# A change to a kernel

A Trainium2 kernel in raw Bass. Each change is traced through the code before it is run; then its result is given, and at the end why.

## The inputs

From the reference program:

~~~python
D_MODEL = 1024
BATCH = 1
SEQ = 512
DEPTH = 4
N_MIXERS = 3
EPS = 1e-6
CHUNK = 128
A_WIDTH = 2 * D_MODEL
A_GROUPS = 8
A_GROUP_DIM = A_WIDTH // A_GROUPS
HEAD_DIM = 128
B_HEADS = D_MODEL // HEAD_DIM
B_PATTERNS = ((128, 1), (512, 4), (2048, 16))
N_B_GROUPS = len(B_PATTERNS)
B_WIDTH = B_HEADS * HEAD_DIM
B_IN_WIDTH = 3 * N_B_GROUPS * B_WIDTH + B_WIDTH
ROPE_DIM = HEAD_DIM // 4
ROPE_THETA = 500000.0
POOL_SIZES = (2, 4, 8, 16)
N_POOL = len(POOL_SIZES)
C_WIDTH = 2 * D_MODEL
C_GROUP = C_WIDTH // N_POOL
N_A = (DEPTH + 2) // 3
N_B = (DEPTH + 1) // 3
N_C = DEPTH // 3
DEPTH_2 = 2
GRID_W = 64
CTX_LEN = 256
N_LAYERS_A = (DEPTH_2 + 2) // N_MIXERS
N_LAYERS_B = (DEPTH_2 + 1) // N_MIXERS
N_LAYERS_C = DEPTH_2 // N_MIXERS
N_MOD = 6
HEAD_DIM_2 = 64
N_HEADS = D_MODEL // (2 * HEAD_DIM_2)
V_HEAD_DIM = 2 * HEAD_DIM_2
Q_BLOCK = 128
ROPE_THETA_2 = 10000.0
D_FF = 4 * D_MODEL
HYENA_EMB_DIM = 33
HYENA_FILTER_ORDER = 64
HYENA_SHORT_WIDTH = 3
CONV_WIDTH = 31
def setup_inputs(seed=0):
    out = dict(first_inputs(seed))
    for name, value in second_inputs(seed + 1).items():
        if name != "x":
            out[name + "_2"] = value
    return out
def setup_inputs(seed=0):
    import zlib
    import numpy as np
    out = dict(_drawn_inputs(seed))
    spreads = {}
    factors = {'b_q_gain': 7.577,
     'b_k_gain': 6.677,
     'norm_mix_pre_2': 3.272,
     'norm_mix_post_2': 4.014,
     'norm_mlp_pre_2': 3.641,
     'norm_mlp_post_2': 4.183,
     'attn_lambda_2': 8.0,
     'attn_subln_2': 7.015,
     'hy_b_in_2': 5.621,
     'hy_b_short_2': 6.767,
     'hy_filt_freq_2': 5.085,
     'hy_b_out_2': 8.0}
    for name, (base, spread) in spreads.items():
        noise = np.random.default_rng([zlib.crc32(name.encode()), seed]).standard_normal(out[name].shape)
        drawn = base * np.exp(spread * noise) if base else spread * noise
        out[name] = jnp.asarray(drawn.astype(out[name].dtype))
    for name, factor in factors.items():
        out[name] = (out[name] * factor).astype(out[name].dtype)
    return out
~~~

## The kernel

This version passes the check below. Parts that the changes do not touch are left out, as marked.

~~~python
from contextlib import ExitStack
import numpy as np
import concourse.bass as bass
from concourse import mybir
F32 = mybir.dt.float32
F32R = mybir.dt.float32r
BF16 = mybir.dt.bfloat16
ALU = mybir.AluOpType
ACT = mybir.ActivationFunctionType
AX = mybir.AxisListType
P = 128
S = 512
D = 1024
KD = D // P
TT = S // P
# ... lines 16 to 50 left out
class Signal:
    def __init__(self, sem, step, counted):
        self.sem, self.step, self.counted = sem, step, counted
        self.n, self.at = 0, {}
    def did(self, *event):
        self.n += self.step
        self.at[event] = self.n
        return self.sem, self.step
    def also(self, *event):
        self.at[event] = self.n
    def of(self, *event):
        return self.sem, (self.counted[event] if self.counted is not None else 1)
# ... lines 63 to 65 left out
    def then_inc(self, *a):
        return self
    def wait_ge(self, *a):
        return self
    def sem_inc(self, *a):
        return self
    def matmul(self, *a, **k):
        return self
# ... lines 74 to 89 left out
def panels_of(I):
    src, at = [], {}
    def add(w, k0, n0, *name):
        at[name] = len(src)
# ... lines 94 to 98 left out
        for half in range(2):
# ... lines 100 to 110 left out
    mixer_a("A0", 0)
# ... lines 112 to 136 left out
    mlp("M0", 0)
# ... lines 138 to 141 left out
    mlp("M1", 1)
    return src, at
def setting(nc, ctx, I):
    E = Env()
# ... lines 146 to 150 left out
    E.x = sb("x", [P, KD, S])
    E.Yh, E.Yl = phase(("Yh", [P, KD, S], F32R), ("Yl", [P, KD, S], F32R))
    _, E.hdX = phase(("overYl7", [P, 2 * KD - 1, S], F32), ("hdX", [64, S], F32))
    E.fY, = phase(("fY", [P, 2 * KD, S], F32))
    E.wtH, _, E.pwH = phase(("wtH", [P, TT, 512], F32), ("overY1", [P, TT, S], F32), ("pwH", [P, 4, S], F32))
    sb("overY", [P, 2 * KD, S])
    E.Wr, = phase(("Wr", [P, SLOTS, 2048], F32))
    E.Wl = sb("Wl", [P, SLOTS, 2048], F32R)
    E.Wh = sb("Wh", [P, SLOTS, 2048], F32R)
    E.ones, E.ident = sb("ones", [P, P]), sb("ident", [P, P])
    E.PK = sb("PK", [P, NCOL])
    E.mod = sb("mod", [P, 112])
    E.GC = sb("GC", [P, 2, 5, KD])
    E.sc2 = sb("sc2", [P, KD, 2])
    E.eps = sb("eps", [P, 2])
    E.acc = sb("acc", [P, S])
    E.rc = sb("rc", [P, 2, TT])
    E.rs = sb("rs", [P, 2, S])
    E.sq = sb("sq", [P, 2, S])
    E.tmp = sb("tmp", [P, 4, S])
    E.ps = [ctx.enter_context(nc.psum_tensor(f"ps{b}", [P, S], F32)) for b in range(4)]
    E.psx = ctx.enter_context(nc.psum_tensor("psx", [P, 4, S], F32))
    E.psf = E.psx[:].rearrange("p b n -> p (b n)")
    E.tmpf = E.tmp[:].rearrange("p b n -> p (b n)")
    E.kspec = nc.dram_tensor("kspec", (2, TT, P, D), F32).ap()
    sb("line", [P, 16])
    with ExitStack() as over:
        E.Ah, E.Al = sb("Ah", [P, KD, S], F32R, over), sb("Al", [P, KD, S], F32R, over)
        E.stage, E.rows = phase(("stage", [P, TT, D], F32), ("rows", [P, 4, P], F32))
        E.vA, E.wsT, E.bA, E.szA, E.modw, E.macc, E.ssA, E.vst = phase(
            ("vA", [P, TT, AW], F32), ("wsT", [P, 8, P], F32), ("bA", [P, 8, P], F32), ("szA", [P, 2, S], F32),
            ("modw", [P, 2, 2, 512], F32), ("macc", [P, 512], F32), ("ssA", [P, 16], F32), ("vst", [P, 2, S], F32))
        E.QB, E.KB, E.VB, E.maskB, E.PB, E.ropeB, E.stB = phase(
            ("QB", [P, 3, 2, S], F32), ("KB", [P, 3, 2, S], F32), ("VB", [P, 3, TT, 256], F32),
            ("maskB", [P, 27 * P], BF16), ("PB", [P, 2304], F32), ("ropeB", [32, 2, S], F32),
            ("stB", [P, TT, 4], F32))
        E.xcC, E.s0C, E.s1C, E.Ch, E.Cl, E.szC, E.cntC = phase(
            ("xcC", [P, 2, S + 16], F32), ("s0C", [P, S + 16], F32), ("s1C", [P, S + 16], F32),
            ("Ch", [P, 4, S], F32R), ("Cl", [P, 4, S], F32R), ("szC", [P, 4, S], F32), ("cntC", [P, 4, S], F32))
        (E.QD1, E.KD1, E.VD1, E.QD0, E.KD0, E.VD0, E.Uh, E.Ul, E.PD, E.ropeD, E.stD, E.colF) = phase(
            ("QD1", [P, 2, S], F32), ("KD1", [P, 2, NK], F32), ("VD1", [P, TT + CT, 256], F32),
            ("QD0", [P, 2, S], F32), ("KD0", [P, 2, NK], F32), ("VD0", [P, TT + CT, 256], F32),
            ("Uh", [P, KD, CTX], F32R), ("Ul", [P, KD, CTX], F32R), ("PD", [P, 2, NK], F32),
            ("ropeD", [P, 2, S], F32), ("stD", [P, 24], F32), ("colF", [P, 16], F32))
        E.cst, E.xctx, E.csq, E.zF, E.kF, E.aF, E.hdF, E.w1F, E.w2F = phase(
            ("cst", [P, CT, D], F32), ("xctx", [P, KD, CTX], F32), ("csq", [P, 4, CTX], F32), ("zF", [33, S], F32),
            ("kF", [64, S], F32), ("aF", [64, S], F32), ("hdF", [64, 2, S], F32), ("w1F", [33, 64], F32), ("w2F", [64, 2, 64], F32))
        _, E.hsF, E.tabF = phase(("overD1", [P, 8, S], F32), ("hsF", [P, 2, 2, TT, 512], F32), ("tabF", [P, 2, TT, 256], F32))
        E.yt, = phase(("yt", [P, KD, S], F32))
        E.x0H, E.wH, _, E.uH = phase(("x0H", [P, KD, S], F32), ("wH", [P, KD, S], F32), ("over1", [P, 2, TT, 512], F32),
                                     ("uH", [P, 2, S + 2], F32))
    E.dlF, E.woF, E.decF, E.kcF = phase(("dlF", [P, D], F32), ("woF", [64, 2 * D], F32), ("decF", [P, 2, S], F32), ("kcF", [P, 2, 2, 512], F32))
    E.leave, = phase(("leave", [P, TT, D], F32))
    E.kS11, _, E.tabI, _, E.tabH, E.kS10, _, E.soH = phase(
        ("kS11", [P, 2, 2, 512], F32), ("overAh", [P, TT, S], F32), ("tabI", [P, 2, 2, 512], F32), ("over0", [P, TT + 2 * KD, S], F32),
        ("tabH", [P, 2, TT, 256], F32), ("kS10", [P, 2, 2, 512], F32), ("overu", [P, TT, 512], F32), ("soH", [P, 512], F32))
    _, E.sumH = phase(("over00", [P, 4 * KD + TT, S], F32), ("sumH", [P, 4, S], F32))
    E.kS0 = E.fY[:].rearrange("p (w h f) n -> p w h f n", w=2, h=2)[:, :, 1, :, :]
    E.p1D = E.rs[:].rearrange("p a n -> p (a n)")[:, 0:NK]
    E.wsr = E.vst[:].rearrange("p a n -> p (a n)").rearrange("p (g n) -> p g n", g=8)
    E.QD, E.KD, E.VD = (E.QD0, E.QD1), (E.KD0, E.KD1), (E.VD0, E.VD1)
    E.lamD = E.PD[:, 0, 0:256].rearrange("p (a n) -> p a n", a=4)
    E.panels, E.at = panels_of(I)
    E.I = I
# ... lines 215 to 229 left out
def shift(E, l, c, k, ctx=False):
# ... lines 231 to 233 left out
    E.signals = {n: Signal(s, step, counted and counted[n]) for n, (s, step) in sems.items()}
    E.T, E.X, E.HI, E.LO, E.A, E.V, E.G = (E.signals[n] for n in ("tile", "aux", "hi", "lo", "act", "dve", "pool"))
    E.RAW = [E.signals[f"raw{s}"] for s in range(SLOTS)]
    E.MODW = [E.signals["modw0"], E.signals["modw1"]]
    E.STK = [E.signals[f"stk{n}"] for n in range(4)]
# ... lines 239 to 256 left out
def pool_program(E, pool):
    A, V, G, HI, LO, X = E.A, E.V, E.G, E.HI, E.LO, E.X
    x, tmp = E.x, E.tmp
# ... lines 260 to 270 left out
    def norm(L, hi, lo, cols=S):
        for k in range(1, KD, 2):
            pool.wait_ge(*A.of("nh", L, k))
            pool.tensor_tensor(lo[:, k, :], tmp[:, k % 4, 0:cols], hi[:, k, :].bitcast(F32), ALU.subtract).then_inc(*G.did("h", L, k))
# ... lines 275 to 284 left out
        for half in range(2):
# ... lines 286 to 326 left out
    def post(L, half=None):
# ... lines 328 to 331 left out
        if half is not None:
# ... lines 333 to 342 left out
    def attention():
        norm("D", E.Ah, E.Al)
        norm("U", E.Uh, E.Ul, CTX)
# ... lines 346 to 348 left out
        for half in range(2):
# ... lines 350 to 356 left out
    def mlp(L, half=None):
        norm(L, E.Ah, E.Al)
        for iq in range(4):
            for n in range(4):
                ahead(L, "i", iq, n)
                if L == "M0" and iq + n == 0:
# ... lines 363 to 384 left out
            pool.tensor_tensor(t, sums[:, 3, :], ks, ALU.mult).then_inc(*G.did("H", "mr", half, fi))
            pool.tensor_tensor(mi, sums[:, 2, :], ks, ALU.mult).then_inc(*G.did())
            pool.tensor_tensor(u, sums[:, 3, :], kc, ALU.mult).then_inc(*G.did("H", "mi", half, fi))
# ... lines 388 to 390 left out
            pool.tensor_tensor(mi, mi, u, ALU.add).then_inc(*G.did("H", "mirror", half, fi))
# ... lines 392 to 406 left out
    mixer_a("A0")
    G.also("end", "A0")
    mixer_b()
    G.also("end", "B")
    mixer_c()
    G.also("end", "C")
    mixer_a("A3")
    G.also("end", "A3")
    attention()
    G.also("end", "D")
    mlp("M0", 1)
    G.also("end", "M0")
    hyena()
# ... lines 420 to 426 stand in the diff
    def into(b):
        if b in emptied:
            pe.wait_ge(*emptied[b])
    def begin(*name):
        pe.wait_ge(*LO.of(E.at[name]))
        return E.at[name]
    def used(p):
        T.also("used", p)
    def mm3(o, ah, al, bh, bl, first, last):
        pe.matmul(o, ah, bh, start=first, stop=False)
# ... lines 437 to 440 left out
    def tile_f(p, n, hi, lo, b, event, emptied_by, ready=None, kt=KD, cols=S):
        into(b)
        for k in range(kt):
            if ready:
                pe.wait_ge(*ready(k))
            m = mm3(bank[b][:, 0:cols], part(E.Wh, p, k, n * P, n * P + P, kt), part(E.Wl, p, k, n * P, n * P + P, kt),
                    hi[:, k, :], lo[:, k, :], k == 0, k == kt - 1)
        m.then_inc(*T.did(*event))
        emptied[b] = emptied_by
    def tile_t(p, pair, hi, lo, b, event, emptied_by, ready=None):
        into(b)
# ... lines 452 to 457 left out
        m.then_inc(*T.did(*event))
        emptied[b] = emptied_by
    def first_f(L, p, banks, events, emptied_by):
        for b in banks:
            into(b)
        for k in range(KD):
# ... lines 464 to 468 left out
            for f, b in enumerate(banks):
                m = pe.matmul(bank[b], part(E.Wh, p, k, f * P, f * P + P, KD), Al[:, k, :], start=False, stop=(k == KD - 1))
                if k == KD - 1:
                    m.then_inc(*T.did(*events[f]))
                    emptied[b] = emptied_by[f]
    def first_t(L, p):
        for t in range(TT):
            into(t)
        for k in range(KD):
            pe.wait_ge(*A.of("nh", L, k))
            for t in range(TT):
                for W in (E.Wh, E.Wl):
                    pe.matmul(bank[t][:, 0:256], Ah[:, k, t * P:(t + 1) * P], part(W, p, k, 0, 256, KD), start=(k == 0 and W is E.Wh), stop=False)
# ... lines 482 to 486 left out
        for t in range(TT):
            emptied[t] = V.of(L, "v", 0, t // 2)
# ... lines 489 to 492 left out
    def awake(n):
        into(5)
        for _ in range(n):
            pe.matmul(bank[5][:, 0:P], ident[:], ones[:], start=True, stop=True)
    def rms_sum(src, o, event, cols=S):
        for t in range(cols // P):
            m = pe.matmul(o[:, t:t + 1], src[:, t * P:(t + 1) * P], ones[:, 0:1], start=True, stop=True)
        m.then_inc(*X.did(*event))
    def rms_spread(o, event):
        for t in range(TT):
            m = pe.matmul(o[:, t * P:(t + 1) * P], rc[:, 0, t:t + 1].to_broadcast([P, P]), ident[:], start=True, stop=True)
        m.then_inc(*X.did(*event))
    def norm_sums(L, before):
        into(6)
        awake(10)
        pe.wait_ge(*V.of("acc", before))
        rms_sum(E.acc, psx[:, 2, :], ("rsum", L))
        emptied[6] = A.of("rsq", L)
        into(7)
        awake(3)
        pe.wait_ge(*V.of("rinv", L))
# ... lines 514 to 521 stand in the diff
                context(n)
            p = begin(L, "o", half, n)
            for f in range(2):
                c = 2 * n + f
                tile_f(p, f, Yh, Yl, c % 4, (L, "o", half, c), V.of(L, "o", half, c), y_ready(L, half) if c < 2 else None)
            used(p)
    def preamble():
        pe.wait_ge(*E.signals["ld_x"].of(TT - 1))
        pe.wait_ge(*E.signals["ld_ident"].of())
        pe.wait_ge(*V.of("ones"))
        for k in range(KD):
            b = k % 4
            into(b)
            for t in range(TT):
                m = pe.transpose(bank[b][:, t * P:(t + 1) * P], E.stage[:, t, k * P:(k + 1) * P], ident[:])
            m.then_inc(*X.did("x_t", k))
            emptied[b] = V.of("x", k)
            if k:
                pe.wait_ge(*A.of("xsq", k - 1))
                square_sum(k - 1, ("xss", k - 1))
        pe.wait_ge(*A.of("xsq", KD - 1))
        square_sum(KD - 1, ("summed", "A0"))
        emptied[6] = A.of("rsq", "A0")
        pe.wait_ge(*E.signals["ld_rows"].of(sum(len(p) for p in PACKS) - 1))
        off = 0
        for n, p in enumerate(PACKS):
            r = sum(c for _, c in p)
            m = pe.transpose(psx[:, 0, off:off + r], E.rows[0:r, n, :], ident[0:r, 0:r])
# ... lines 550 to 556 stand in the diff
        def mod_sum(nb):
            whos = (0, 1) if j == 0 and nb < 4 else (0,)
            if nb == 0:
                into(5)
            for who in whos:
                pe.wait_ge(*V.of("mac", L, nb, who))
                t = E.szA[:, 0, :] if who else E.macc[:]
                for r in range(4):
                    c = nb * 4 + 64 * who + r
                    m = pe.matmul(psx[:, 1, c:c + 1], t[:, r * P:(r + 1) * P], ones[:, 0:1], start=True, stop=True)
                m.then_inc(*X.did("modsum", L, nb, who))
# ... lines 568 to 578 left out
        for g in range(8):
            b = 2 + g // 4
            into(4 + b)
            m = pe.transpose(psx[:, b, (g % 4) * P:(g % 4) * P + P], E.wsr[:, g, :], ident[:])
            if g % 4 == 3:
                m.then_inc(*X.did(L, "wsT", g // 4))
                emptied[4 + b] = V.of(L, "wsT", g // 4)
        for half in range(2):
            for q in range(4 * half, 4 * half + 4):
# ... lines 588 to 593 left out
                for f in range(2):
                    into(4 + 2 * f)
# ... lines 596 to 599 left out
                    emptied[4 + 2 * f] = V.of(L, "mixr", q, f)
# ... lines 601 to 605 left out
            if half:
                T.also("h_end", L)
                emptied[5] = V.of("mod", L)
            out(L, half)
    def mixer_b():
        QB, KB, VB, PB = E.QB, E.KB, E.VB, E.PB
        turn = (7, 2, 3)
        norm_sums("B", "A0")
        def ssq(i, t):
            r = t % 2
            into(6 + r)
            pe.wait_ge(*A.of("B", "sq", i, t))
            pe.matmul(psx[:, 2 + r, :], ones[:], sq[:, r, :], start=True, stop=True).then_inc(*X.did("B", "ssq", i, t))
            emptied[6 + r] = A.of("B", "sqrt", i, t)
        def scores(i, u):
            hh, j = B_UNITS[u]
            for b in (4, 5, 6):
                into(b)
# ... lines 624 to 632 left out
            for pos, g, t, c in runs:
                m = pe.matmul(psf[:, pos * P:(pos + c) * P], QB[:, g, hh, j * P:(j + 1) * P], KB[:, g, hh, t * P:(t + c) * P],
                              start=True, stop=True)
            m.then_inc(*X.did("B", "s", i, u))
            for b in (4, 5, 6):
                emptied[b] = V.of("B", "sc", i, u)
        def flip(i, n):
# ... lines 640 to 642 left out
            into(b)
            pe.wait_ge(*V.of("B", "pn", i, u))
            for r in range(w):
                m = pe.transpose(bank[b][:, r * P:(r + 1) * P], PB[:, po + r * P:po + (r + 1) * P], ident[:])
            m.then_inc(*X.did("B", "flip", i, n))
            X.also("B", "flipped", i, u)
            emptied[b] = (A if n % 2 else V).of("B", "fe", i, n)
        def values(i, n):
# ... lines 651 to 653 left out
            if q0 == 0 and u % TT == 0:
                into(hh)
# ... lines 656 to 661 left out
            if q0 + 4 >= len(bl) and u % TT == TT - 1:
                emptied[hh] = V.of("B", "yz", i, hh)
# ... lines 664 to 725 left out
    def context(n):
# ... lines 727 to 729 left out
        if n < 3:
            into(7)
# ... lines 732 to 735 left out
            emptied[7] = V.of("F", "a", n)
        if n < 2:
            for pair in (2 * n, 2 * n + 1):
                b = 4 + 2 * (pair % 2)
                into(b)
                for k in (2 * pair, 2 * pair + 1):
                    for t in range(CT):
                        m = pe.transpose(bank[b][:, k % 2 * CTX + t * P:k % 2 * CTX + (t + 1) * P], E.cst[:, t, k * P:(k + 1) * P], ident[:])
                m.then_inc(*X.did("U", "ct", pair))
                emptied[b] = V.of("U", "cx", pair)
        if n in (1, 2):
            if n == 1:
                into(5)
            for k in range(4 * n - 4, 4 * n):
                pe.wait_ge(*A.of("U", "csq", k))
                pe.matmul(psx[:, 1, 0:CTX], ones[:], E.csq[:, k % 4, :], start=(k == 0), stop=(k == KD - 1)).then_inc(
                    *X.did(*(("U", "css", k) if k < KD - 1 else ("summed", "U"))))
            emptied[5] = A.of("rsq", "U")
    def beside(half, n, e):
# ... lines 755 to 761 stand in the diff
                pe.wait_ge(*E.signals["ld_t"].of(1))
        into(b)
        for k in (2 * e, 2 * e + 1):
            m = pe.matmul(bank[b], E.tabF[:, w, k, fi * P:(fi + 1) * P], E.hsF[:, half, w, k, :], start=(k == 2 * e), stop=(k == 2 * e + 1))
        m.then_inc(*X.did("F", "k", half, fi, w, e))
        emptied[b] = A.of("F", "odd" if e else "even", half, fi, w)
    def post(L, last, half=None):
        beside(half, 0, 0)
        into(7)
        if half is None:
            awake(10)
        pe.wait_ge(*V.of("acc", L))
        rms_sum(E.acc, psx[:, 3, :], ("rsum2", L))
        if half is None:
            awake(3)
        pe.wait_ge(*V.of("rinv2", L))
        rms_spread(psx[:, 3, :], ("spread2", L))
        emptied[7] = V.of("pt", L, 6)
        if last:
# ... lines 781 to 795 stand in the diff
        def tile(i, s):
            b = d_bank(i, s)
            if s < 2:
                p = begin("D", "q", i)
                tile_f(p, s, Ah, Al, b, ("D", "q", i, s), A.of("D", "q", i, s))
                if s == 1:
                    used(p)
            elif s in (2, 4):
                f = s // 2 - 1
                p = begin("D", "k", i)
                tile_f(p, f, Ah, Al, b, ("D", "kl", i, f), A.of("D", "kl", i, f))
                if f and i:
                    used(p)
            elif s == 3:
                p = begin("D", "k", i)
                into(b)
                for f in range(2):
                    for k in range(KD):
                        if i + f == 0:
                            pe.wait_ge(*h_ready("U")(k))
# ... lines 816 to 818 left out
                emptied[b] = V.of("D", "kc", i)
# ... lines 820 to 825 left out
                tile_t(p, pair, hi, lo, b, ("D", "v", i, u), V.of("D", "v", i, u))
                if u == 2:
                    used(p)
        def scores(g):
            i, h, j = g // 8, g // TT % 2, g % TT
            for b in (4, 5, 6, 7):
                into(b)
# ... lines 833 to 835 left out
            for k0, k1 in ((0, S), (S, NK)):
                for r in range(2):
                    m = pe.matmul(psf[:, 2 * S * r + k0:2 * S * r + k1], q[64 * r:64 * r + 64, h, j * P:(j + 1) * P], k[64 * r:64 * r + 64, h, k0:k1], start=True, stop=True)
                    if k0:
                        m.then_inc(*X.did("D", "s", g))
            emptied[4] = emptied[5] = A.of("D", "exp", g, 0)
            emptied[6] = emptied[7] = A.of("D", "exp", g, 1)
        def flip(g):
            into(0)
            pe.wait_ge(*V.of("D", "cmb", g))
            for t in range(4):
                m = pe.transpose(bank[0][:, t * P:(t + 1) * P], E.PD[:, g % 2, t * P:(t + 1) * P], ident[:])
            m.then_inc(*X.did("D", "f0", g))
            emptied[0] = A.of("D", "e0", g)
            into(1)
            for t in range(2):
                m = pe.transpose(bank[1][:, t * P:(t + 1) * P], E.PD[:, g % 2, (4 + t) * P:(5 + t) * P], ident[:])
            m.then_inc(*X.did("D", "f1", g))
            emptied[1] = V.of("D", "e1", g)
        def values(g):
            i, h, j = g // 8, g // TT % 2, g % TT
            c = 2 * (g % 2)
            if j == 0:
                into(2)
            if g % 8 == 0:
                pe.wait_ge(*V.of("D", "v", i, 2))
            for t in range(6):
# ... lines 863 to 866 left out
                m = pe.matmul(bank[2][:, j * P:(j + 1) * P], E.VD[i % 2][:, t, h * P:(h + 1) * P], tmpf[:, c * S + t * P:c * S + (t + 1) * P],
                              start=(t == 0), stop=(t == 5))
            m.then_inc(*X.did("D", "pv", g))
            emptied[2] = A.of("D", "hc", g // TT)
        def sums(h):
            b = 6 if h == D_HEADS - 1 else 0
            pe.wait_ge(*A.of("D", "hc", h))
            into(b)
            rms_sum(sq[:, 0, :], bank[b], ("D", "rs", h))
            emptied[b] = A.of("D", "rq", h)
        def spread(h):
            b = 6 if h == D_HEADS - 1 else 0
            into(b)
            pe.wait_ge(*V.of("D", "ri", h))
            rms_spread(bank[b], ("D", "sp", h))
            emptied[b] = V.of("D", "yn", h)
        def first_out(p, heads):
            for k in heads:
                pe.wait_ge(*y_ready("D", 0)(k))
                for c in range(2):
                    if k == 0:
                        into(c)
                    m = mm3(bank[c], part(E.Wh, p, k, c * P, c * P + P, KD), part(E.Wl, p, k, c * P, c * P + P, KD), Yh[:, k, :], Yl[:, k, :],
                            k == 0, k == KD - 1)
                    if k == KD - 1:
                        m.then_inc(*T.did("D", "o", 0, c))
                        emptied[c] = V.of("D", "o", 0, c)
        def filt(half, t, r):
# ... lines 895 to 899 left out
            into(3)
            pe.matmul(bank[3], lhs, E.woF[:, r * D + c0:r * D + c0 + 512], start=True, stop=True).then_inc(*X.did("F", "w", half, t, r))
            emptied[3] = V.of("F", "m2" if r else "m1", half, t)
        def step(n, f):
# ... lines 904 to 915 left out
            if n >= 6 and (n - 3) % TT == 3:
                spread((n - 3) // TT)
# ... lines 918 to 926 left out
            if n == 23:
                T.also("h_end", "D")
            step(n, FILTER_AT.get(n))
        p = begin("D", "o", 0, 0)
        first_out(p, range(3))
        sums(D_HEADS - 1)
        first_out(p, range(3, 5))
        spread(D_HEADS - 1)
        first_out(p, range(5, KD))
        used(p)
# ... lines 937 to 946 stand in the diff
                if iq + n == 0:
                    first_f(L, p, (0, 1), [(L, "i", 0, c) for c in range(2)], [A.of(L, "relu", 0, c) for c in range(2)])
                    used(p)
                    continue
                for f in range(2):
                    c = 2 * n + f
                    tile_f(p, f, Ah, Al, c % 4, (L, "i", iq, c), A.of(L, "relu", iq, c))
                used(p)
            if iq == 3:
                T.also("h_end", L)
# ... lines 957 to 965 stand in the diff
                b = 4 + k
                into(b)
                pe.wait_ge(*V.of("H", "w", 4 * half + k))
                w = E.wH[:, 4 * half + k, :].rearrange("p (i e) -> p e i", e=2)
                for t in range(TT):
                    m = pe.transpose(bank[b][:, t * P:(t + 1) * P], w[:, t // 2, t % 2 * P:(t % 2 + 1) * P], ident[:])
                m.then_inc(*X.did("H", "t", half, k))
                emptied[b] = V.of("H", "wt", half, k)
        def forward(half, fi, b0):
            if half + fi == 0:
# ... lines 976 to 978 left out
            for w in range(2):
                for e in range(2):
                    b = b0 + 2 * w + e
                    into(b)
                    for k in (2 * e, 2 * e + 1):
                        m = pe.matmul(bank[b], E.tabH[:, w, k, fi * P:(fi + 1) * P], wt[:, k, :], start=(k == 2 * e), stop=(k == 2 * e + 1))
                    emptied[b] = V.of("H", "pre" if e else "ys", half, fi)
            m.then_inc(*X.did("H", "f", half, fi))
        def back(half, n, b):
            into(b)
# ... lines 989 to 994 left out
            emptied[b] = V.of("H", "y", 0, 4 * half + n)
# ... lines 996 to 1002 left out
                    tile_f(p, f, Ah, Al, (nb + f) % 4, ("H", "i", m, part_, f), A.of("H", "u", m, part_, f))
# ... lines 1004 to 1026 left out
    def output():
        for q in range(2):
            pe.wait_ge(*V.of("px", "M1", 4 * q + 2))
            pe.wait_ge(*G.of("px", "M1", 4 * q + 3))
            for t in range(TT):
                b = (4, 5, 6, 3, 0, 1, 2, 7)[4 * q + t]
                into(b)
                for k in range(4):
                    m = pe.transpose(bank[b][:, k * P:(k + 1) * P], x[:, 4 * q + k, t * P:(t + 1) * P], ident[:])
# ... lines 1036 to 1040 left out
    mixer_a("A0", 0, None)
    end("A0")
# ... lines 1043 to 1050 left out
    mlp("M0", False, 1)
    end("M0")
    hyena()
    mlp("M1", True)
    output()
def act_program(E, act):
    T, X, A, V, G, HI, RAW, MODW, STK = E.T, E.X, E.A, E.V, E.G, E.HI, E.RAW, E.MODW, E.STK
    x, tmp, tmpf, sq, rc, rs, psx, psf, ps, eps, acc = E.x, E.tmp, E.tmpf, E.sq, E.rc, E.rs, E.psx, E.psf, E.ps, E.eps, E.acc
# ... lines 1059 to 1067 left out
            split(p)
    def gate(before):
        act.wait_ge(*T.of("end", before))
        act.wait_ge(*X.of("end", before))
        act.wait_ge(*V.of("end", before))
        act.wait_ge(*G.of("end", before))
    def inverse(o, n_feat, done, event):
        act.wait_ge(*X.of(*done))
        act.activation(rc[:, 0, 0:TT], o[:, 0:TT], ACT.Sqrt, bias=eps[:, 0:1], scale=1.0 / n_feat).then_inc(*A.did(*event))
    def root(L, summed, cols=S):
        act.wait_ge(*X.of("summed", summed))
# ... lines 1079 to 1091 stand in the diff
            if bias and k % 2:
                act.activation(hi[:, k, :], t, ACT.Identity, bias=bias(k)).then_inc(*A.did("nh0", L, k))
                act.activation(t, t, ACT.Identity, bias=bias(k)).then_inc(*A.did("nh", L, k))
            elif bias:
                act.activation(hi[:, k, :], t, ACT.Identity, bias=bias(k)).then_inc(*A.did("nh", L, k))
            else:
                act.activation(hi[:, k, :], t, ACT.Copy).then_inc(*A.did("nh", L, k))
        if half is not None:
            halves(half, 3)
    def out(L, half, squares, src, before):
        for n in range(4):
            beside = L == "A3" and half
            if beside and n < 2:
                context(n)
            if n == 3 and squares and not beside:
                act.activation(rc[:, 1, 0:1], eps[:, 0:1], ACT.Sqrt).then_inc(*A.did())
            if squares:
                for f in range(2):
# ... lines 1110 to 1113 left out
                    act.activation(sq[:, c % 2, :], src[:, c, :], ACT.Square).then_inc(*A.did(L, "osq", c))
                    if beside and f == 0 and n < 3:
# ... lines 1116 to 1118 left out
            if beside and n == 2:
                root("U", "U", CTX)
    def context(n):
        for k in range(4 * n, 4 * n + 4):
            act.wait_ge(*V.of("U", "cx", k // 2))
            if n:
                act.wait_ge(*X.of("U", "css", k - 4))
            act.activation(E.csq[:, k % 4, :], E.xctx[:, k, :], ACT.Square).then_inc(*A.did("U", "csq", k))
    def preamble():
        act.dma_start(E.ident[:], I["k_ident"]).then_inc(*E.signals["ld_ident"].did())
# ... lines 1129 to 1131 left out
            for name, cnt in p:
                act.dma_start(E.rows[r:r + cnt, n, :], flat_rows(I[name])).then_inc(*E.signals["ld_rows"].did(c))
                r += cnt
                c += 1
        act.wait_ge(*V.of("eps"))
        act.activation(rc[:, 1, 0:1], eps[:, 0:1], ACT.Sqrt).then_inc(*A.did())
        for k in range(KD):
            act.wait_ge(*V.of("x", k))
            if k >= 2:
                act.wait_ge(*X.of("xss", k - 2))
# ... lines 1142 to 1148 stand in the diff
        act.activation(E.sc2[:, :, 0], E.PK[:, COL["c_2"]:COL["c_2"] + KD], ACT.Silu).then_inc(*A.did())
        act.activation(E.sc2[:, :, 1], E.PK[:, COL["c_ctx_2"]:COL["c_ctx_2"] + KD], ACT.Silu).then_inc(*A.did("sc2"))
    def mixer_a(L, j, before, y_before):
        ssA = E.ssA
        if before:
            gate(before)
        else:
            act.wait_ge(*X.of("PK"))
        act.dma_start(E.wsr, I["a_w_s"][j].rearrange("g i j -> i g j")).then_inc(*E.signals["ld_a"].did(L, "ws"))
        act.dma_start(E.bA[:].rearrange("p g n -> p (g n)"),
                      I["a_b_s"][j].rearrange("g i -> (g i)").partition_broadcast(P)).then_inc(*E.signals["ld_a"].did(L, "bs"))
        norm(L, E.Ah, before, summed=None if before else L)
# ... lines 1161 to 1167 left out
        for n in range(8):
# ... lines 1169 to 1173 left out
            for u in range(2):
# ... lines 1175 to 1178 left out
                for jj in range(2):
# ... lines 1180 to 1182 left out
                    act.activation(sq[:, jj, 0:256], ps[b][:, jj * 256:(jj + 1) * 256] if n else ps[b + jj][:, 0:256], ACT.Square,
# ... lines 1184 to 1219 left out
    def mixer_b():
# ... lines 1221 to 1225 left out
        gate("A0")
# ... lines 1227 to 1229 left out
        norm("B", E.Ah, "A0", summed=None)
        def sqrt(i, t):
# ... lines 1232 to 1235 left out
            act.activation(rs[:, r, :], psx[:, 2 + r, :], ACT.Sqrt, bias=eps[:, 0:1], scale=1.0 / P).then_inc(*A.did("B", "sqrt", i, t))
# ... lines 1237 to 1242 left out
        def gates(i, f):
            act.wait_ge(*T.of("B", "z", i, f))
            act.wait_ge(*X.of("B", "ssq", i, 10 + f))
            act.activation(sq[:, f, :], ps[2 + f][:], ACT.Silu).then_inc(*A.did("B", "z", i, f))
        for i in range(4):
            t = 0
            for g in range(3):
                for qk in range(2):
                    for f in range(2):
# ... lines 1252 to 1259 left out
                        act.activation(sq[:, t % 2, :], ps[b][:], ACT.Square).then_inc(*A.did("B", "sq", i, t))
# ... lines 1261 to 1276 left out
            for n in range(len(B_GROUPS) + 2):
# ... lines 1278 to 1289 left out
                if whole is not None and whole % TT == TT - 1:
# ... lines 1291 to 1298 left out
    def y(i, hh):
        act.wait_ge(*V.of("B", "yz", i, hh))
        if i + hh == 0:
            act.wait_ge(*T.of("A0", "o", 1, 7))
        act.activation(Yh[:, 2 * i + hh, :], rs[:, hh, :], ACT.Copy).then_inc(*A.did("B", "yh", i, hh))
    def mixer_c():
# ... lines 1305 to 1307 left out
        norm("C", E.Ah, "B", summed=None)
# ... lines 1309 to 1348 left out
        act.dma_start(colF[0:64, 2:3], I["hy_filt_b2_2"][0, 1].rearrange("(p a) -> p a", a=1)).then_inc(*LDF.did(5))
        act.dma_start(colF[0:64, 3:4], I["hy_filt_freq_2"][0].rearrange("(p a) -> p a", a=1)).then_inc(*LDF.did(6))
        act.dma_start(colF[:, 4:9], I["k_tcol"]).then_inc(*LDF.did(7))
    def post(L, last, half=None):
        inverse(psx[:, 3, :], D, ("rsum2", L), ("rsq2", L))
        A.also("post_in", L)
        if last:
            return
        for i, k in enumerate(POST_ORDER):
            act.wait_ge(*(G if k % 2 else V).of("px", L, k))
# ... lines 1359 to 1370 stand in the diff
            act.activation(spectrum(E, n)[:, 1 + e, :], psx[:, b - 4, :] if b >= 4 else ps[b][:], ACT.Copy).then_inc(*A.did("F", o, half, fi, w))
    def keep(half, pair):
        for n in (2 * pair, 2 * pair + 1):
            fi, w = BESIDE[n]
            act.wait_ge(*G.of("F", "kc", half, fi, w))
            act.dma_start(E.kspec[w].rearrange("(r f) p n -> f p r n", r=2)[fi, :, :, half * 512:half * 512 + 512],
                          spectrum(E, n)[:, 0:2, :]).then_inc(*STK[half + 2 * pair].did(n))
    def attention():
        PD, stD, p1D = E.PD, E.stD, E.p1D
        gate("A3")
        act.activation(E.hdX[:], E.hdF[:, 0, :], ACT.Copy).then_inc(*A.did("F", "hdx"))
        norm("D", E.Ah, "A3", lambda k: shift(E, 0, 0, k), None)
        norm("U", E.Uh, None, lambda k: shift(E, 0, 0, k, True), None, CTX)
# ... lines 1384 to 1402 left out
        def exp(g, r):
# ... lines 1404 to 1410 left out
            act.activation(p1D if r else PD[:, g % 2, :], psf[:, 2 * S * r:2 * S * r + NK], ACT.Exp, bias=stD[:, o + 2 + r:o + 3 + r], scale=0.125,
# ... lines 1412 to 1423 left out
        for n in range(D_UNITS + 3):
# ... lines 1425 to 1440 left out
            if 1 <= n <= D_UNITS and (n - 1) % TT == 3:
# ... lines 1442 to 1445 left out
                act.activation(sq[:, 0, :], ps[2][:], ACT.Square).then_inc(*A.did("D", "hs", h))
                act.activation(acc[:], ps[2][:], ACT.Copy).then_inc(*A.did("D", "hc", h))
            if n >= 5 and (n - 2) % TT == 3:
                h = (n - 2) // TT
                inverse(psx[:, 2, :] if h == D_HEADS - 1 else ps[0][:], P, ("D", "rs", h), ("D", "rq", h))
# ... lines 1451 to 1459 left out
    def mlp(L, l, summed, last, half=None):
        if L == "M0":
# ... lines 1462 to 1464 left out
        norm(L, E.Ah, {"M0": "D", "M1": "H"}[L], lambda k: shift(E, l, 3, k), summed, half=0 if L == "M0" else None)
        ahead(L, "i", 0, 0)
        for iq in range(4):
            for n in range(4):
                for c in (2 * n, 2 * n + 1):
# ... lines 1470 to 1480 left out
                    if c == 0:
                        act.wait_ge(*T.of(*((L, "o", iq - 1, 7) if iq else ({"M0": "D", "M1": "H"}[L], "o", 0, 7))))
                    if L == "M0" and iq == 0 and c in (2, 5):
                        act.wait_ge(*STK[2 * (c // 4)].of(1 + 2 * (c // 4)))
                    act.activation(Yh[:, c, :], tmp[:, b, :], ACT.Copy).then_inc(*A.did(L, "yh", iq, c))
                if L == "M0" and iq + n == 0:
# ... lines 1487 to 1489 left out
                if L == "M0" and iq == 0 and n == 1:
# ... lines 1491 to 1493 left out
    def hyena():
        LDH = E.signals["ld_h"]
        gate("M0")
        norm("H", E.Ah, "M0", lambda k: shift(E, 1, 0, k), "M0+", half=1)
# ... lines 1498 to 1568 left out
    mixer_a("A0", 0, None, None)
    A.also("end", "A0")
# ... lines 1571 to 1578 left out
    mlp("M0", 0, "D+", False, 1)
    A.also("end", "M0")
    hyena()
    A.also("end", "H")
    mlp("M1", 1, "H+", True)
    A.also("end", "M1")
    output()
def dve_program(E, dve):
    T, X, A, V, G, MODW = E.T, E.X, E.A, E.V, E.G, E.MODW
    x, tmp, sq, rc, rs, psx, psf, ps, eps, acc, mod, GC, yt = (
        E.x, E.tmp, E.sq, E.rc, E.rs, E.psx, E.psf, E.ps, E.eps, E.acc, E.mod, E.GC, E.yt)
    Yh, Yl = E.Yh, E.Yl
    def gate(before):
        dve.wait_ge(*T.of("end", before))
        dve.wait_ge(*X.of("end", before))
        dve.wait_ge(*A.of("end", before))
        dve.wait_ge(*G.of("end", before))
    def pinned():
        dve.sem_inc(E.pins, 1)
    def inverse(asked, event):
        dve.wait_ge(*A.of(*asked))
        dve.reciprocal(rc[:, 0, 0:TT], rc[:, 0, 0:TT]).then_inc(*V.did(*event))
    def root(L, cols=S):
        r = rs[:, 0, 0:cols]
# ... lines 1603 to 1616 stand in the diff
            if bias:
                dve.scalar_tensor_tensor(lo[:, k, :], tmp[:, k % 4, 0:cols], bias(k), hi[:, k, :].bitcast(F32), ALU.add, ALU.subtract).then_inc(*V.did("h", L, k))
            else:
                dve.tensor_tensor(lo[:, k, :], tmp[:, k % 4, 0:cols], hi[:, k, :].bitcast(F32), ALU.subtract).then_inc(*V.did("h", L, k))
        for k in range(KD):
            if k >= 4 and k % 2:
                dve.wait_ge(*G.of("h", L, k - 4))
            dve.scalar_tensor_tensor(tmp[:, k % 4, 0:cols], src[:, k, :], gain(k), r, ALU.mult, ALU.mult).then_inc(*V.did("nt", L, k))
            if k % 2:
                low(k - 1)
# ... lines 1627 to 1639 left out
    def square(L, c):
        dve.wait_ge(*A.of(L, "osq", c))
        dve.wait_ge(*(V.of("acc1", L, c - 1) if c else V.of("acc0", L)))
        dve.tensor_tensor(acc[:], acc[:], sq[:, c % 2, :], ALU.add).then_inc(*V.did("acc1", L, c))
# ... lines 1644 to 1661 left out
    def low(src, k, hi_done, event):
        dve.wait_ge(*hi_done)
        dve.tensor_tensor(Yl[:, k, :], src, Yh[:, k, :].bitcast(F32), ALU.subtract).then_inc(*V.did(*event))
    def rope(q, cs, spare, event):
# ... lines 1666 to 1670 left out
        dve.tensor_tensor(q, q, cs[:, 0, :], ALU.mult).then_inc(*V.did(*event))
        return t
    def preamble():
        dve.memset(E.ones[:], 1.0).then_inc(*V.did("ones"))
# ... lines 1675 to 1680 left out
    def mixer_a(L, j, layer, before):
# ... lines 1682 to 1730 left out
        for half in range(2):
            for q in range(4 * half, 4 * half + 4):
                for f in range(2):
                    dve.wait_ge(*(X.of(L, "mix", q - 1, f) if q else X.of(L, "wsT", 1)))
                    dve.tensor_tensor(vst[:, f, :].rearrange("p (t n) -> p t n", t=TT), vA[:, :, q * 256 + f * P:q * 256 + f * P + P],
                                      rv.rearrange("p (t a) -> p t a", a=1).to_broadcast([P, TT, P]), ALU.mult).then_inc(*V.did(L, "vs", q, f))
                for kp in range(4):
                    mod_use(q + 4, kp)
                for f in range(2):
# ... lines 1740 to 1743 left out
                    dve.scalar_tensor_tensor(y.rearrange("p (t n) -> p t n", t=TT), psx[:, 2 * f, :].rearrange("p (t n) -> p t n", t=TT),
                                             pk(E, "a_v_gain", j * 16 + q * 2 + f), bA[:, q:q + 1, :].to_broadcast([P, TT, P]),
# ... lines 1746 to 1767 left out
    def mixer_b():
# ... lines 1769 to 1772 left out
        gate("A0")
# ... lines 1774 to 1778 left out
        def rest(i, t):
# ... lines 1780 to 1782 left out
            dve.reciprocal(rs[:, r, :], rs[:, r, :]).then_inc(*V.did())
# ... lines 1784 to 1787 left out
            dve.scalar_tensor_tensor(dst, tmp[:, t % 3, :], pk(E, "b_k_gain" if qk else "b_q_gain", g), rs[:, r, :],
# ... lines 1789 to 1797 left out
        def scores(i, u):
# ... lines 1799 to 1804 left out
            dve.tensor_tensor_reduce(PB[:, po:po + w], psf[:, 0:w], maskB[:, B_MASK_AT[j]:B_MASK_AT[j] + w], 1.0, 10 * NEG,
# ... lines 1806 to 1815 left out
        def y(i, hh):
            dve.wait_ge(*A.of("B", "z", i, hh))
            dve.tensor_tensor(rs[:, hh, :], ps[hh][:], sq[:, hh, :], ALU.mult).then_inc(*V.did("B", "yz", i, hh))
            low(rs[:, hh, :], 2 * i + hh, A.of("B", "yh", i, hh), ("B", "y", 0, 2 * i + hh))
        for i in range(4):
# ... lines 1821 to 1832 left out
            for n in range(len(B_GROUPS) + 2):
# ... lines 1834 to 1845 left out
                if whole is not None and whole % TT == TT - 1:
# ... lines 1847 to 1901 left out
    def context(c):
# ... lines 1903 to 1905 left out
        if n < 2:
            for pair in (2 * n, 2 * n + 1):
                dve.wait_ge(*X.of("U", "ct", pair))
                dve.tensor_copy(E.xctx[:, 2 * pair:2 * pair + 2, :].rearrange("p k n -> p (k n)"), psx[:, 2 * (pair % 2), :]).then_inc(*V.did("U", "cx", pair))
# ... lines 1910 to 1924 left out
        else:
            root("U", CTX)
    def post(L, which):
        l = 1 if L in ("H", "M1") else 0
        inverse(("rsq2", L), ("rinv2", L))
# ... lines 1930 to 1941 left out
    def attention():
# ... lines 1943 to 1947 left out
        norm("U", lambda k: GC[:, 0, 4, k:k + 1], E.Uh, E.Ul, False, E.xctx, CTX, lambda k: shift(E, 0, 0, k, True))
# ... lines 1949 to 1956 left out
        dve.wait_ge(*G.of("h", "U", 7))
        def turned(q, done, *event):
            dve.wait_ge(*done)
            dve.wait_ge(*V.now())
            t = rope(q, ropeD, sq[:, 1, :], ())
            dve.wait_ge(*V.now())
            dve.tensor_tensor(q, q, t, ALU.add).then_inc(*V.did(*event))
# ... lines 1964 to 1979 left out
        def maxima(g):
            o = 8 * (g % 2)
            dve.wait_ge(*X.of("D", "s", g))
            dve.tensor_reduce(stD[:, o:o + 2], psf.rearrange("p (a n) -> p a n", a=2)[:, :, 0:NK], AX.X, ALU.max).then_inc(*V.did())
# ... lines 1984 to 2015 left out
        for n in range(D_UNITS + 3):
# ... lines 2017 to 2036 left out
            if n >= 5 and (n - 2) % TT == 3:
                h = (n - 2) // TT
                inverse(("D", "rq", h), ("D", "ri", h))
# ... lines 2040 to 2048 left out
    def mlp(L, l, summed, before):
        norm(L, lambda k: GC[:, l, 2, k:k + 1], E.Ah, E.Al, bias=lambda k: shift(E, l, 3, k))
        for iq in range(4):
            for c in range(8):
# ... lines 2053 to 2055 left out
                if L == "M0" and iq == 0 and c in (2, 5):
# ... lines 2057 to 2062 left out
    def hyena():
        uH, x0H, wH, pwH = E.uH, E.x0H, E.wH, E.pwH
        gate("M0")
# ... lines 2066 to 2085 left out
        def product(half, fi, banks):
# ... lines 2087 to 2091 left out
            i, t = sq[:, 1, :], rs[:, 0, :]
# ... lines 2093 to 2169 left out
    mixer_a("A0", 0, 0, None)
    V.also("end", "A0")
# ... lines 2172 to 2179 left out
    mlp("M0", 0, "D+", "D")
    V.also("end", "M0")
    hyena()
    V.also("end", "H")
    mlp("M1", 1, "H+", "H")
    V.also("end", "M1")
# ... lines 2186 to 2268 left out
~~~

## The check

Each version is built for the chip and then run in the instruction-level simulator with its race detector on. The run must end, and the outputs must be finite and agree with the reference within bounds. A version can fail by a data race, a semaphore race, a deadlock, NaN or inf, wrong values, a read of memory that it has not written, or a refusal by the build. The simulator fills memory that was never written with NaN and refuses most reads of bytes that still belong to an earlier tile. The race detector takes semaphore waits and drains, with what follows from them, as order. Queue order serves between TensorE's matmuls and transposes, except in the row-tile case below; on another engine it does not order a compute instruction's write after an earlier compute instruction's read, whatever the distance. It also counts as data races, when nothing orders them, two engines on one PSUM bank and 32-partition quadrant, reads included; two matmuls from different row tiles of one tiling mode into one bank and quadrant; and two Pool instructions in which different Q7 cores both read or both write the same 16 partitions, the cores being counted from each operand's start partition. A wait on an engine's compute instruction covers its earlier compute instructions. Most reads of SBUF or PSUM bytes last written under another tensor's name are refused, padding included.

## Change 1, to the kernel above

~~~diff
--- before.py
+++ after.py
@@ -420,7 +420,7 @@
     mlp("M1")
 def pe_program(E, pe):
     T, X, A, V, G, LO = E.T, E.X, E.A, E.V, E.G, E.LO
-    x, tmp, tmpf, sq, rc, ones, ident, psx, psf = E.x, E.tmp, E.tmpf, E.sq, E.rc, E.ones, E.ident, E.psx, E.psf
+    x, tmp, tmpf, sq, rc, rs, ones, ident, psx, psf = E.x, E.tmp, E.tmpf, E.sq, E.rc, E.rs, E.ones, E.ident, E.psx, E.psf
     Ah, Al, Yh, Yl = E.Ah, E.Al, E.Yh, E.Yl
     bank = [E.ps[b][:] for b in range(4)] + [psx[:, b, :] for b in range(4)]
     emptied = {}
@@ -514,8 +514,18 @@
         rms_spread(psx[:, 3, :], ("spread", L))
         emptied[7] = V.of("nt", L, 7)
         awake(7)
-    def square_sum(k, event, cols=S):
-        pe.matmul(psx[:, 2, 0:cols], ones[:], sq[:, k % 2, 0:cols], start=(k == 0), stop=(k == KD - 1)).then_inc(*X.did(*event))
+    def square_sum(k, event):
+        for q in range(TT):
+            m = pe.matmul(psx[32 * q:32 * q + 32, 2, 0:P], ones[:, 0:32], sq[:, k % 2, q * P:(q + 1) * P], start=(k == 0), stop=(k == KD - 1))
+        m.then_inc(*X.did(*event))
+    def root_spread(L):
+        into(7)
+        pe.wait_ge(*V.of("rinv", L))
+        for q in range(TT):
+            m = pe.matmul(psx[:, 3, q * P:(q + 1) * P], ident[32 * q:32 * q + 32, 32 * q:32 * q + 1].to_broadcast([32, P]), rs[32 * q:32 * q + 32, 0, 0:P],
+                          start=True, stop=True)
+        m.then_inc(*X.did("spread", L))
+        emptied[7] = V.of("nt", L, 7)
     def out(L, half, done=0):
         for n in range(done, 4):
             if L == "A3" and half:
@@ -550,7 +560,9 @@
             off += r
         m.then_inc(*X.did("PK"))
         emptied[4] = V.of("PK")
-        awake(24)
+        awake(4)
+        root_spread("A0")
+        awake(8)
     def mixer_a(L, j, before):
         if before:
             norm_sums(L, before)
@@ -755,7 +767,7 @@
         if half is None:
             return
         fi, w = BESIDE[n]
-        b = ((4, 5), (2, 3), (4, 5), (6, 7))[n][e]
+        b = ((4, 5), (2, 3))[n % 2][e]
         if n + e == 0:
             pe.wait_ge(*G.of("F", "hs", half, TT - 1))
             if half == 0:
@@ -781,15 +793,25 @@
             return
         beside(half, 0, 1)
         beside(half, 1, 0)
+        after = {"D": "M0", "M0": "H", "H": "M1"}[L]
         into(6)
         for k in range(KD):
             pe.wait_ge(*A.of("psq", L, k))
             square_sum(k, ("pss", L, k) if k < KD - 1 else ("summed", L + "+"))
             if k == 2:
                 beside(half, 1, 1)
-        emptied[6] = A.of("rsq", {"D": "M0", "M0": "H", "H": "M1"}[L])
+            if k in (4, 5):
+                beside(half, 2, k - 4)
+        emptied[6] = A.of("rsq", after)
         if half is None:
-            awake(24)
+            awake(4)
+        else:
+            beside(half, 3, 0)
+        root_spread(after)
+        if half is None:
+            awake(6)
+        else:
+            beside(half, 3, 1)
     def attention():
         norm_sums("D", "A3")
         hd = E.hdX[:].rearrange("p (i e) -> p e i", e=2)
@@ -937,10 +959,6 @@
         out("D", 0, 1)
         post("D", False, 0)
     def mlp(L, last, half=None):
-        if L == "M0":
-            for n in (2, 3):
-                for e in range(2):
-                    beside(0, n, e)
         for iq in range(4):
             for n in range(4):
                 p = begin(L, "i", iq, n)
@@ -957,9 +975,6 @@
             out(L, iq)
         post(L, last, half)
     def hyena():
-        for n in (2, 3):
-            for e in range(2):
-                beside(1, n, e)
         wt = E.wtH
         def turned(half):
             for k in range(TT):
@@ -1079,13 +1094,11 @@
         act.activation(rs[:, 0, 0:cols], psx[:, 1 if L == "U" else 2, 0:cols], ACT.Sqrt, bias=eps[:, 0:1], scale=1.0 / D).then_inc(*A.did("rsq", L))
     def norm(L, hi, free, bias=None, summed=True, cols=S, half=None):
         if summed and L != "A0":
-            root(L, summed)
+            root(L, summed, P)
         elif not summed and L != "U":
             inverse(psx[:, 2, :], D, ("rsum", L), ("rsq", L))
         if free:
             act.wait_ge(*T.of("h_end", free))
-        if half is not None:
-            halves(half, 2)
         for k in range(KD):
             t = tmp[:, k % 4, 0:cols]
             act.wait_ge(*V.of("nt", L, k))
@@ -1142,7 +1155,7 @@
             act.activation(sq[:, k % 2, :], x[:, k, :], ACT.Square).then_inc(*A.did("xsq", k))
             if k == 1:
                 split(0)
-        root("A0", "A0")
+        root("A0", "A0", P)
         split(1)
     def condition():
         act.wait_ge(*V.of("PK"))
@@ -1359,12 +1372,12 @@
             if i >= 2:
                 act.wait_ge(*X.of("pss", L, i - 2))
             act.activation(sq[:, i % 2, :], x[:, k, :], ACT.Square).then_inc(*A.did("psq", L, i))
-            if half is not None and i in (1, 4):
+            if half is not None and i in (1, 4, 6):
                 halves(half, i // 3)
     def halves(half, n):
         fi, w = BESIDE[n]
         for e, o in ((0, "even"), (1, "odd")):
-            b = ((4, 5), (2, 3), (4, 5), (6, 7))[n][e]
+            b = ((4, 5), (2, 3))[n % 2][e]
             act.wait_ge(*X.of("F", "k", half, fi, w, e))
             if n + e == 0:
                 act.wait_ge(*T.of("M0" if half else "D", "o", 3 if half else 0, 7))
@@ -1603,14 +1616,15 @@
         dve.wait_ge(*A.of("rsq", L))
         dve.reciprocal(r, r).then_inc(*V.did("rinv", L))
     def norm(L, gain, hi, lo, summed=True, src=x, cols=S, bias=None):
-        if summed or L == "U":
+        if L == "U":
             r = rs[:, 0, 0:cols]
-            if summed:
-                root(L)
             dve.wait_ge(*V.of("rinv", L))
         else:
             r = psx[:, 3, 0:cols]
-            inverse(("rsq", L), ("rinv", L))
+            if summed:
+                root(L, P)
+            else:
+                inverse(("rsq", L), ("rinv", L))
             dve.wait_ge(*X.of("spread", L))
         def low(k):
             dve.wait_ge(*A.of("nh", L, k))
~~~

### Trace

1. Hunks in the diff's order.
   - `pe_program` gains the name `rs`.
   - `square_sum` becomes four matmuls of M=32 into `psx[32q:32q+32, 2, 0:128]` (bank 6). New `root_spread` issues four K=32 matmuls from `rs` into `psx[:, 3, :]` (bank 7), signals `("spread", L)` and sets `emptied[7]`.
   - `preamble`: `awake(24)` becomes `awake(4)`, `root_spread("A0")`, `awake(8)`.
   - `beside`: the banks for n=2,3 become (4,5) and (2,3).
   - PE `post`: filter pairs n=2 and n=3 move in, plus `root_spread(after)`.
   - PE `mlp` and `hyena`: the leading `beside` loops go.
   - ACT `norm`: `root(L, summed, P)`, and `halves(half, 2)` goes.
   - ACT preamble: `root("A0", "A0", P)`.
   - ACT `post`: `halves` at i = 1, 4, 6. The bank table in `halves` matches `beside`.
   - DVE `norm`: for summed layers r is `psx[:, 3, 0:cols]`, after `root(L, P)` and a wait on `X.of("spread", L)`.

2. `square_sum`, values. For q=0 the lhsT is `ones[:, 0:32]` (K=128, M=32) and the rhs is `sq[:, k%2, 0:128]`, so partitions 0-31 of bank 6 each hold the column sums of tokens 0-127. q=3 gives partitions 96-127 the sums of tokens 384-511. Starts at 0/32/64/96 are legal column tiles by the Trainium skill's tensor engine page.

3. Does `start=(k == 0)` in one q clear another q's partial sums? The skill's PSUM page bounds the zero region by bank and the quadrants written. Each q writes exactly one quadrant, and later k use start=False. k=0 sets, k=3 adds, k=7 stops. All four use all 128 rows, so no row tile differs, and different column tiles may share a bank in disjoint partitions. The increment sits on q=3, and MATMULs complete in program order. Sound.

4. Root. ACT reads `psx[:, 2, 0:128]`, all 128 partitions written, into `rs[:, 0, 0:128]`, then signals rsq. DVE's `root(L, P)` waits for rsq, takes the reciprocal of the same 128 columns in place and signals rinv. In the norms of these layers nothing reads `rs[:, 0, 128:512]`, since r is now PSUM. "U" keeps `root("U", CTX)` and bank 5, and its own matmuls do not call `square_sum`, so dropping `cols` hurts nothing there.

5. `root_spread`, values. For q=1, lhsT = `ident[32:64, 32:33]` broadcast to [32,128]: the first of its 32 rows is one, the others zero. The rhs is `rs[32:64, 0, 0:128]`. Each output partition receives row 32 of `rs`, tokens 128-255, at columns 128-255. q=0 and q=3 behave alike with columns 0-127 and 384-511. Arithmetic is right, both operands start at the same partition, and the fp32 output is 512 bytes per matmul in one 2 KiB bank.

6. `root_spread`, placement in the array. The operands of q=0 start at partition 0 with K=32, those of q=1 at 32, q=2 at 64, q=3 at 96. The row tile comes from where lhsT and rhs start, so these are four different row tiles of one tiling mode, 32 rows by 128 columns. What do they write? `psx[:, 3, q * P:(q + 1) * P]`: all 128 partitions, thus all four quadrants, of bank 7 each time. Columns are disjoint, but the bank and quadrants are the same.

7. Is there order between q=0 and q=1? The loop is
   `for q in range(TT): m = pe.matmul(psx[:, 3, ...], ident[32 * q:...], rs[32 * q:...], start=True, stop=True)`
   with no wait inside it and only one `then_inc`, after the loop. The remaining candidate is TensorE queue order. The skill's PSUM page says different row tiles cannot access one bank at the same time, that software must synchronise them, and that two such writes raise the collision error even though they share the engine. The check's own rule excludes queue order across row tiles and counts this pair as a data race. Nothing closes it.

8. Comparison with the printed code that does use row tiles: D's `scores` takes `q[64 * r:64 * r + 64, ...]` and writes `psf[:, 2 * S * r + ...]`, so r=0 goes to banks 4-5 and r=1 to banks 6-7. Each row tile has its own banks. `rms_spread` uses K=128 throughout. The new function lacks either separation. There is a further effect within bank 7: each of the four uses start=True and clears bits, but no later matmul accumulates on them, so the values survive in a sequential model.

9. When is it reached? First in `preamble`, after the PK transposes. `into(7)` has no earlier entry that matters, then `V.of("rinv", "A0")`. That increment comes from DVE `norm("A0")`, which needs rsq, which needs X "summed" from earlier on the PE queue. No cycle; the four matmuls execute. `post` reaches them again for M0, H and M1.

10. Moved filter pairs. n=2 at k=4,5 uses banks 4 and 5, which wait for ACT "even"/"odd" of n=0, given by `halves(half, 0)` at i=1. `halves(half, 2)` at i=6 waits for X of n=2, issued after k=5 needed only psq 4 and 5. n=3 in banks 2,3 waits for `halves(half, 1)` at i=4. `halves(half, 3)` in `norm` comes after nh, which follows spread, and `beside(half, 3, 1)` follows `root_spread` on PE. No deadlock. Later tiles in banks 2,3 use `emptied`.

11. The removed `halves(half, 2)` used to stand after the `h_end` wait. Its replacement stands after the `halves(half, 0)` wait on the last "o" tile, which is later on the PE queue than `h_end`. The filter combination on GpSimd is left out, so spectrum reuse cannot be judged.

12. DVE reading bank 7: it waits for X "spread", and `emptied[7] = V.of("nt", L, 7)` guards reuse. For "A0", `awake(8)` writes bank 5 only. No cross-engine conflict there.

13. Weighing: values, waits and bank recycling hold on the printed lines. The certain fault is in `root_spread`, where four unordered matmuls from row tiles 0, 32, 64 and 96 write bank 7 in the same quadrants, met already for "A0". The forecast is a data race. A refusal of the partition-96 operands is less likely, since such positions are legal.

Verdict before the run: it fails with a data race (chance of passing: 5 in 100).

### Result

The version failed with a data race.

~~~text
PsumBankConflict: PSUM bank conflict (core 0): PE WRITE(psx) and the earlier PE WRITE(psx) both use PSUM bank 7, partitions 0-31, and nothing orders them: the earlier instruction is PE instruction #73 and engine PE is only synchronized with PE instructions through #68. PSUM collision: two Tensor Engine matmuls from different row tiles (stationary operands at SBUF partitions 0 and 32, tiling mode 32x128) write the same PSUM bank quadrant (partitions 0-127 and 0-127) without ordering. The PE array runs different row tiles of one tiling mode concurrently; on trn2 this is NRT error 1004 (PSUM_COLLISION) at 4 or more fp32 columns per matmul and silently wrong sums at 1-2 columns.
Prior Instruction I-621 :  PE Matmult wait:S[dve]>=12 out=[dt.float32@psx_set+1536:[[2048, 128], [1, 128]]] in=[dt.float32@rs_set:[[1024, 32], [1, 128]], dt.float32@ident_set:[[128, 32], [0, 128]]] start_tensor_calc=True stop_tensor_calc=True tile_size=(32, 128) tile_position=(0, 0) 
Current Instruction I-622 :  PE Matmult out=[dt.float32@psx_set+1664:[[2048, 128], [1, 128]]] in=[dt.float32@rs_set+32768:[[1024, 32], [1, 128]], dt.float32@ident_set+4128:[[128, 32], [0, 128]]] start_tensor_calc=True stop_tensor_calc=True tile_size=(32, 128) tile_position=(32, 0) 
~~~

## Trying a fix

Steps 6 and 7 found this fault. I-621 and I-622 are q=0 and q=1 of `root_spread`, with row tiles 0 and 32 writing bank 7 from `psx` +1536 and +1664. A repair must give all four matmuls one row tile; full-height operands do that without waits.

~~~diff
--- before.py
+++ after.py
@@ -523,5 +523,5 @@
         pe.wait_ge(*V.of("rinv", L))
         for q in range(TT):
-            m = pe.matmul(psx[:, 3, q * P:(q + 1) * P], ident[32 * q:32 * q + 32, 32 * q:32 * q + 1].to_broadcast([32, P]), rs[32 * q:32 * q + 32, 0, 0:P],
+            m = pe.matmul(psx[:, 3, q * P:(q + 1) * P], ident[:, 32 * q:32 * q + 1].to_broadcast([P, P]), rs[:, 0, 0:P],
                           start=True, stop=True)
         m.then_inc(*X.did("spread", L))
~~~

Column 32q of `ident` over 128 rows still selects row 32q of `rs`, and ACT and DVE write all 128 partitions before `rinv`, so no NaN enters the sum. Every matmul uses the whole array height, so queue order serves in bank 7. `square_sum` differs only in column tiles. The remaining risk is a second fault in the moved filter pairs, whose spectrum buffers rest on left-out lines; a pass is more likely. Chance of passing: 77 in 100.

The patched version deadlocked.

~~~text
DeadlockException: Deadlock detected!
simulate(): machine quiescent with 41 timeline(s) still parked — deadlock:
  core 0 I-14940: parked on DeviceAcquire { device: Engine { engine: PE, component: WAIT_STAGE }, role: OTHER, parts: DeviceParts { mask: 65535, mode: 0 } }
  core 0 I-14940: parked on SemWait { wait: SyncWait { sync_type: semaphore, id: 105, ant_name: Some("dve"), wait_mode: sem_ge_imm, wait_value: Some(1718), wait_reg: None }, receive_overhead_ns: 29 }
  core 0 I-14941: parked on DeviceAcquire { device: Engine { engine: PE, component: WAIT_STAGE }, role: OTHER, parts: DeviceParts { mask: 65535, mode: 0 } }
  core 0 I-14942: parked on DeviceAcquire { device: Engine { engine: PE, component: WAIT_STAGE }, role: OTHER, parts: DeviceParts { mask: 65535, mode: 0 } }
[cut]
~~~

### A second try, on top of the first

The collision is gone, and a deadlock it hid now shows. PE instruction I-14940 waits for `dve` 1718; the cut message names no event, but the printed code has one cycle. `post("M0", False, 1)` calls `root_spread("H")`, which waits for DVE's `("rinv", "H")`. DVE's `hyena` first passes `gate("M0")`, which waits for `X.of("end", "M0")`. `end("M0")` follows `mlp` on PE, so its X count likely includes `("spread", "H")`. ACT's `gate("M0")` likewise precedes `("rsq", "H")`. The change put the `root_spread(after)` line before that marker. This repair issues the spread after the marker, in the same PE order. M0's spread gets the same placement, since D likely has a marker too; M1's next `norm` has no gate and keeps its place.

~~~diff
--- before.py
+++ after.py
@@ -806,11 +806,8 @@
         if half is None:
             awake(4)
+            root_spread(after)
+            awake(6)
         else:
             beside(half, 3, 0)
-        root_spread(after)
-        if half is None:
-            awake(6)
-        else:
-            beside(half, 3, 1)
     def attention():
         norm_sums("D", "A3")
@@ -960,4 +957,7 @@
         post("D", False, 0)
     def mlp(L, last, half=None):
+        if L == "M0":
+            root_spread(L)
+            beside(0, 3, 1)
         for iq in range(4):
             for n in range(4):
@@ -976,4 +976,6 @@
         post(L, last, half)
     def hyena():
+        root_spread("H")
+        beside(1, 3, 1)
         wt = E.wtH
         def turned(half):
~~~

The PE instructions keep their order, but the end markers no longer count the spread, so both gates can open and `rsq` and `rinv` can follow. The filter products left before the markers need only ACT copies made inside `post`. A race in the spectrum buffers or over memory reused by the moved `halves` could still be hidden, since those lines are left out; the gate cycle itself is closed. Chance of passing: 77 in 100.

The patched version passed the check.

The run confirms both edits together on this check; the patched version was not run on a chip. The row-tile fault is cured and the gate can open, with the product n=3, e=1 kept behind the spread. The change gives up three things: the K=32 operands of `root_spread`, the place of the spreads of M0 and H inside `post`, and that of the product n=3, e=1 behind them. "A repair must give all four matmuls one row tile" is too strict: a bank for each row tile, as in D's `scores`, or waits between the matmuls would also remove the collision. "need only ACT copies" is false: `beside(half, 0, 0)` also waits for `G.of("F", "hs", half, TT - 1)`. The body of `end` and D's marker were guesses, and M0's move was not tested alone.

## Why change 1 failed

The deciding rule for the first fault stands in the check's text and the Trainium skill's PSUM page: TensorE queue order does not serve across row tiles of one tiling mode that write one bank and quadrant. `rms_spread` was protected by using all 128 rows, and D's `scores` by giving each row tile its own banks.

The second fault follows another rule: an engine may not be made to wait for a count that includes an increment which itself needs that engine's later work. The message shows only a wait of the PE for `dve` 1718, so this cycle is inferred from the printed gates and the patched run. Before the change, `post("M0", False, 1)` issued no spread of H, so the end marker of M0 asked for nothing that ACT and DVE produce after their gates.

A chip would be harmed by the first fault: the PSUM page measured error 1004 for such writes at 4 or more fp32 columns, and these have 128.

The trace in hindsight. The forecast was right. Steps 6 and 7 decided it. Step 10 is false in "No deadlock", and step 13 in saying that the waits hold: neither follows the spread of H past `end("M0")` to the gates of ACT and DVE. The first run stopped before this cycle; the second run deadlocked, and the patched version, which issues that spread after the marker, passed. Step 10 on the filter pairs rests partly on left-out consumers, and step 11 says so. The patched version keeps n=2 and the first product of n=3 in `post`, and issues the second product of n=3 after the spread in `mlp` and `hyena`; the check passed with them placed so.

To carry over. When a change starts the operands of several matmuls at different partitions, so that they use different row tiles of one tiling mode, check whether the outputs of the different row tiles share a PSUM bank and quadrant; disjoint columns and TensorE queue order do not separate them. When it adds a signal before an end marker, check that no engine waits for that marker before doing the work that the signal needs.
